# A change to a kernel

A Trainium2 kernel in Tile. Each change is traced through the code before it is run; then its result is given, and at the end why.

## The inputs

From the reference program:

~~~python
D_MODEL = 2048
BATCH = 1
SEQ = 256
DEPTH = 1
DEC_BATCH = 8
DEC_SEQ = 1
PAST_LEN = 256
PAGE_SIZE = 128
N_HEADS = 8
HEAD_DIM = 128
KV_HEADS = 2
HPG = N_HEADS // KV_HEADS
ATTN_DIM = N_HEADS * HEAD_DIM
KV_DIM = KV_HEADS * HEAD_DIM
POOL_DIM = D_MODEL - ATTN_DIM
POOL_WINDOWS = (2, 4, 8, 16)
POOL_GROUPS = len(POOL_WINDOWS)
POOL_GW = POOL_DIM // POOL_GROUPS
POOL_BUF = max(POOL_WINDOWS) - 1
N_BRANCH = 3
PROJ_DIM = ATTN_DIM + 2 * N_BRANCH * KV_DIM + N_BRANCH * N_HEADS + POOL_DIM
ROT_DIM = HEAD_DIM // 4
ROPE_THETA = 500000.0
CMP_LEN = 32
CMP_STRIDE = 16
CMP_HID = HEAD_DIM
SEL_BLOCK = 64
SEL_TOPK = 16
WINDOW = 512
WIN_QBLK = 128
SEL_QBLK = 64
D_FF = 4 * D_MODEL
EPS = 1e-6
SCALE = HEAD_DIM ** -0.5
FORCE_SCORE = 1e4
NEG_INF = -1e30
kernel_name = 'nsa_pool_hybrid_step'
_drawn_inputs = setup_inputs
def setup_inputs(seed: int = 0) -> dict:
    key = jax.random.key(seed)
    ks = jax.random.split(key, 24)
    f32 = jnp.float32
    nrm = lambda k, shape, scale: jax.random.normal(k, shape, f32) * scale
    gain = lambda k: 1.0 + 0.05 * jax.random.normal(k, (DEPTH, D_MODEL), f32)
    n_pages = PAST_LEN // PAGE_SIZE
    n_used = DEC_BATCH * n_pages
    n_phys = n_used + max(1, n_used // 4)
    wb = min(WINDOW, PAST_LEN)
    page_table = jax.random.permutation(ks[5], n_phys)[:n_used].reshape(DEC_BATCH, n_pages).astype(jnp.int32)
    return {
        'x_prompt': nrm(ks[0], (BATCH, SEQ, D_MODEL), 1.0),
        'x_sample': nrm(ks[1], (DEC_BATCH, DEC_SEQ, D_MODEL), 1.0),
        'cache_kv': nrm(ks[2], (DEPTH, n_phys, PAGE_SIZE, 4, KV_HEADS, HEAD_DIM), 1.0),
        'state_win_kv': nrm(ks[3], (DEPTH, DEC_BATCH, wb, 2, KV_HEADS, HEAD_DIM), 1.0),
        'state_pool': nrm(ks[4], (DEPTH, DEC_BATCH, POOL_BUF, POOL_DIM), 1.0),
        'page_table': page_table,
        'norm_mix_pre': gain(ks[6]),
        'w_in': nrm(ks[7], (DEPTH, D_MODEL, PROJ_DIM), D_MODEL ** -0.5),
        'cmp_pos_k': nrm(ks[8], (DEPTH, CMP_LEN, HEAD_DIM), 0.1),
        'cmp_w1_k': nrm(ks[9], (DEPTH, CMP_LEN * HEAD_DIM, CMP_HID), (CMP_LEN * HEAD_DIM) ** -0.5),
        'cmp_w2_k': nrm(ks[10], (DEPTH, CMP_HID, HEAD_DIM), CMP_HID ** -0.5),
        'cmp_pos_v': nrm(ks[11], (DEPTH, CMP_LEN, HEAD_DIM), 0.1),
        'cmp_w1_v': nrm(ks[12], (DEPTH, CMP_LEN * HEAD_DIM, CMP_HID), (CMP_LEN * HEAD_DIM) ** -0.5),
        'cmp_w2_v': nrm(ks[13], (DEPTH, CMP_HID, HEAD_DIM), CMP_HID ** -0.5),
        'pool_w': nrm(ks[14], (DEPTH, POOL_GROUPS, POOL_GW, POOL_GW), POOL_GW ** -0.5),
        'pool_scale': 0.5 + 0.1 * jax.random.normal(ks[15], (DEPTH, POOL_DIM), f32),
        'w_o': nrm(ks[16], (DEPTH, D_MODEL, D_MODEL), D_MODEL ** -0.5),
        'norm_mix_post': gain(ks[17]),
        'norm_mlp_pre': gain(ks[18]),
        'w_up': nrm(ks[19], (DEPTH, D_MODEL, D_FF), D_MODEL ** -0.5),
        'w_down': nrm(ks[20], (DEPTH, D_FF, D_MODEL), D_FF ** -0.5),
        'norm_mlp_post': gain(ks[21]),
    }
def setup_inputs(seed=0):
    import zlib
    import numpy as np
    out = dict(_drawn_inputs(seed))
    spreads = {}
    factors = {'cmp_pos_k': 8.0}
    for name, (base, spread) in spreads.items():
        noise = np.random.default_rng([zlib.crc32(name.encode()), seed]).standard_normal(out[name].shape)
        drawn = base * np.exp(spread * noise) if base else spread * noise
        out[name] = __import__('jax').numpy.asarray(drawn.astype(out[name].dtype))
    for name, factor in factors.items():
        out[name] = (out[name] * factor).astype(out[name].dtype)
    return out
~~~

## The kernel

This version passes the check below. Parts that the changes do not touch are left out, as marked.

~~~python
from contextlib import ExitStack
import numpy as np
import concourse.bass as bass
import concourse.tile as tile
from concourse import mybir
from concourse._compat import with_exitstack
F32 = mybir.dt.float32
F32R = mybir.dt.float32r
I32 = mybir.dt.int32
AF = mybir.ActivationFunctionType
ALU = mybir.AluOpType
AX = mybir.AxisListType
D = 2048
SEQ = 256
NB = 8
T = SEQ + NB
HD = 128
NH = 8
KT = D // 128
# ... lines 20 to 24 left out
EPS = 1e-6
# ... lines 26 to 39 left out
def _constants():
    c = np.zeros((128, NCST), np.float32)
    def put(name, a):
        o, w = _OFF[name]
        a = np.asarray(a, np.float32)
        c[:a.shape[0], o:o + w] = a.reshape(a.shape[0], w)
# ... lines 46 to 56 left out
    tq = np.arange(256).reshape(2, 128)
    ok = (n16[None, None, :] < NCMP) & (16 * n16[None, None, :] + 31 <= tq[:, :, None])
# ... lines 59 to 67 left out
    cg, cb, cc = col // 128, (col // 16) % 8, col % 16
# ... lines 69 to 81 left out
    for i, w in enumerate(POOLW):
# ... lines 83 to 91 left out
def nsa_pool_step(ctx: ExitStack, tc: tile.TileContext, ins, outs):
# ... lines 93 to 97 left out
    def pool(stack, name, bufs, side="left", **kw):
        return stack.enter_context(tc.tile_pool(name=name, bufs=bufs, side=side, reuse_waits="tile", **kw))
    PS = bass.MemoryType.PSUM
    const = pool(ctx, "const", 1)
# ... lines 102 to 106 left out
    def pmain():
        return ps_main.tile([128, 512], F32, name="pm", tag="pm")
    def pmisc():
        return ps_misc.tile([128, 512], F32, name="px", tag="px")
    def pacc(tag):
        return ps_acc.tile([128, 512], F32, name="pa", tag=tag)
    cs = const.tile([128, NCST], F32, name="cs")
# ... lines 114 to 121 left out
    h_hi = hp.tile([128, KT, T], F32R, name="h_hi")
    h_lo = hp.tile([128, KT, T], F32R, name="h_lo")
    xT = big.tile([128, KT, T], F32, name="xT", tag="X")
    allk = list(range(KT))
    plan, raws, halves = [], {}, {}
    done = {"dma": 0, "conv": 0}
    more = {"from": 0, "to": 0}
    def chunk(src, a, b):
        plan.append((src, a, b))
        return len(plan) - 1
    def dma_to(n):
        while done["dma"] < min(n, len(plan)):
            i = done["dma"]
            src, a, b = plan[i]
            raw = wp.tile([128, 2048], F32, name="raw", tag="raw")
            dst = raw[:, :a * b].rearrange("p (a b) -> p a b", a=a)
            if i == 0:
                for h in range(2):
                    s_ = slice(h * (a // 2), (h + 1) * (a // 2))
                    nc.sync.dma_start(dst[:, s_], src[:, s_])
            else:
                nc.sync.dma_start(dst, src)
            raws[i] = raw
            done["dma"] += 1
    def conv_to(h, held=None):
        while done["conv"] <= min(h, 2 * len(plan) - 1):
            i, j = divmod(done["conv"], 2)
            dma_to(i + 1)
            _, a, b = plan[i]
# ... lines 151 to 153 left out
            if more["from"] <= h_ < more["to"]:
                t_ = more["tiles"][(h_ - more["from"]) // 2]
                o = 2048 * ((h_ - more["from"]) % 2)
# ... lines 157 to 161 left out
            def low(wl=wl, r=r, wh=wh):
                nc.vector.tensor_tensor(wl, r, wh.bitcast(F32), op=ALU.subtract)
            if held is None:
                low()
            else:
                held.append(low)
# ... lines 168 to 171 left out
    def mm3(out, wh, wl, xh, xl, first, last):
        nc.tensor.matmul(out, wh, xh, start=first, stop=False)
        nc.tensor.matmul(out, wh, xl, start=False, stop=False)
        nc.tensor.matmul(out, wl, xh, start=False, stop=last)
# ... lines 176 to 178 left out
    def linear(chunks, xh, xl, evac, before=None, held=None):
        ps = [pmain() for _ in range(4)]
        n = len(chunks)
        for ci, (c, k0) in enumerate(chunks):
            for h in range(2):
                if before:
                    before(2 * ci + h)
                hh = 2 * c + h
                conv_to(hh + 1)
                wh, wl = halves.pop(hh)
                for m in range(4):
                    s = slice(m * 128, (m + 1) * 128)
                    for k in range(2):
                        kk = k0 + 2 * h + k
                        mm3(ps[m][:, :T], wh[:, k, s], wl[:, k, s], xh[:, kk, :], xl[:, kk, :],
                            ci == 0 and h == 0 and k == 0, ci == n - 1 and h == 1 and k == 1)
                    if m == 0:
                        conv_to(hh + 2, held if ci == n - 1 and h == 1 else None)
                    if ci == n - 1 and h == 1:
                        evac(m, ps[m])
                    yield
# ... lines 200 to 204 left out
    def tick():
# ... lines 206 to 208 left out
        for _, _, fn in due:
            fn()
    def flush():
        while waiting:
            tick()
    def run(main, fill=None, ratio=1.0):
        acc_ = 0.0
        for _ in main:
            tick()
            acc_ += ratio
            while fill is not None and acc_ >= 1.0:
                acc_ -= 1.0
                if next(fill, "end") == "end":
                    fill = None
    def idle(n):
        for _ in range(n):
            yield
    def chain(*gens):
        for g_ in gens:
            yield from g_
    def drain(gen):
        for _ in gen:
            pass
    def merge(a, b, na, nb):
        ea = eb = 0.0
        live = {"a": a, "b": b}
        while live:
            k = "a" if ("b" not in live or ("a" in live and ea / na <= eb / nb)) else "b"
            if next(live[k], "end") == "end":
                del live[k]
                continue
            if k == "a":
                ea += 1
            else:
                eb += 1
            yield
# ... lines 245 to 247 left out
    z_kvw = lin_plan(w_in, 0, 2048, allk)
    z_u0 = lin_plan(w_in, 0, 2584, allk)
# ... lines 250 to 255 left out
    o_pool = [lin_plan(w_o, 0, 512 * q, list(range(8, 16))) for q in range(4)]
    o_attn = [lin_plan(w_o, 0, 512 * q, list(range(8))) for q in range(4)]
    NFC = DFF // 128 // FFC
    ups, downs = [], []
    for fc in range(NFC):
        ups.append([lin_plan(w_up, 0, fc * FFC * 128 + 512 * q, allk) for q in range(FFC // 4)])
        downs.append([lin_plan(w_down, fc * FFC * 128, 512 * q, list(range(FFC))) for q in range(4)])
# ... lines 263 to 284 left out
    pt_i = const.tile([1, 16], I32, name="pt_i")
# ... lines 286 to 289 left out
    for t_, src in ((pes[0], pos_k), (pes[1], pos_v), (w2t[0], w2_k), (w2t[1], w2_v)):
        nc.sync.dma_start(t_, src[0])
    ones = const.tile([128, 128], F32, name="ones")
    nc.vector.memset(ones, 1.0)
    warm = const.tile([1, 2], F32, name="warm")
    nc.vector.memset(warm, 1.0)
    nc.scalar.activation(warm[:, 0:1], warm[:, 1:2], AF.Sqrt)
    ss = const.tile([128, 10], F32, name="ss")
    nc.vector.memset(ss, 0.0)
    gains = const.tile([128, 72], F32, name="gains")
    g1, g2, g3, g4, gsc = (gains[:, 0:16], gains[:, 16:32], gains[:, 32:48], gains[:, 48:64], gains[:, 64:72])
    def gain_columns(a, b):
        pg = pacc("pP")
# ... lines 303 to 313 left out
    def x_parts(j):
        for k in range(2):
            kt = 2 * j + k
            nc.scalar.activation(h_hi[:, kt, :], xT[:, kt, :], AF.Copy, scale=g1[:, kt:kt + 1])
        for k in range(2):
            kt = 2 * j + k
            nc.vector.scalar_tensor_tensor(h_lo[:, kt, :], xT[:, kt, :], g1[:, kt:kt + 1],
                                           h_hi[:, kt, :].bitcast(F32), op0=ALU.mult, op1=ALU.subtract)
    def x_squares(c):
        for i in range(2):
            src = xr[c // 2][:, c % 2, i, :]
            nc.scalar.activation(src, src, AF.Square, accum_out=ss[:, 4 * i + c:4 * i + c + 1])
    x_transposes(0)
    gain_columns(0, 16)
    pxs = pacc("pS")
    nc.tensor.transpose(pxs[:, :128], xs_rows, ident)
    nc.vector.tensor_copy(xT[:, :, SEQ:T], pxs[:, :128].rearrange("p (t c) -> p c t", t=NB))
    conv_to(0)
    x_parts(0)
    conv_to(1)
    x_transposes(1)
    x_parts(1)
# ... lines 336 to 350 stand in the diff
        nc.vector.memset(s2[:, 2:3], 1.0)
        yield
        pr2 = pmisc()
# ... lines 354 to 360 stand in the diff
            w = 128 if i < 2 else NB
            nc.vector.tensor_scalar(dg[:, i * 128:i * 128 + w], ident[:, :w], rtok[:, i:i + 1], None, op0=ALU.mult)
        yield from idle(3)
        pr = pmisc()
        nc.tensor.matmul(pr[:, :T], ones, dg, start=True, stop=True)
        nc.vector.tensor_copy(rB, pr[:, :T])
        gain_columns(16, 72)
        yield
        nc.gpsimd.tensor_tensor(zc[:, 0:2, :], zc[:, 0:2, :], rB[:, None, :].to_broadcast([128, 2, T]), op=ALU.mult)
        nc.gpsimd.tensor_tensor(zc[:, 2:4, :], zc[:, 2:4, :], rB[:, None, :].to_broadcast([128, 2, T]), op=ALU.mult)
        yield
    zq = [zp.tile([128, 4, T], F32, name=f"zq{i}") for i in range(2)]
# ... lines 373 to 375 left out
    zw = zp.tile([128, 4, T], F32, name="zw")
    def z_evac(dst):
        def f(m, ps):
            nc.vector.tensor_tensor(dst(m), ps[:, :T], rB, op=ALU.mult)
        return f
    half_swap = list(range(16, 32)) + list(range(16))
    cosb, sinb = C("cos", 32), C("sin", 32)
    def rope(v, sw=None, eng=nc.gpsimd):
        if sw is None:
            sw = tp.tile([128, 2, T], F32, name="sw", tag="sm", bufs=2)[:32]
        nc.vector.stream_shuffle(sw, v, half_swap)
        eng.tensor_tensor(sw, sw, sinb[:, None, :].to_broadcast([32, 2, T]), op=ALU.mult)
        nc.vector.tensor_tensor(v, v, cosb[:, None, :].to_broadcast([32, 2, T]), op=ALU.mult)
        eng.tensor_tensor(v, v, sw, op=ALU.add)
    pages = []
    def load_pages():
        for j in range(16):
            pages.append(nc.sync.value_load(pt_i[0:1, j:j + 1], min_val=0, max_val=cache.shape[1] - 1))
    def page_rows(dst, b, page, slot):
        nc.sync.dma_start(dst, cache[0, bass.ds(pages[2 * b + page], 1), :, slot].rearrange("o p g d -> p (o g d)"))
    gw = tp.tile([128, KT, 32], F32, name="gw", tag="gw", bufs=1)
    G = const.tile([128, 3, 24], F32, name="G")
    def gates():
        nc.vector.tensor_tensor(gw, gw, g1[:, :, None].to_broadcast([128, KT, 32]), op=ALU.mult)
# ... lines 400 to 409 left out
        for i, (a, n) in enumerate(((0, 128), (128, 128), (256, 8))):
# ... lines 411 to 413 left out
            nc.vector.tensor_scalar(G[:n, i, :], G[:n, i, :], 1.0, None, op0=ALU.add)
            nc.vector.reciprocal(G[:n, i, :], G[:n, i, :])
# ... lines 416 to 419 left out
    def split(dst_h, dst_l, src):
        nc.scalar.activation(dst_h, src, AF.Copy)
        nc.vector.tensor_tensor(dst_l, src, dst_h.bitcast(F32), op=ALU.subtract)
# ... lines 423 to 426 left out
    cmp_loaded = ([], [])
    def cmp_load(slot):
        b = len(cmp_loaded[slot])
        if b < NB:
            rows = tp.tile([128, 2, 256], F32, name="rows", tag="s2", bufs=5)
            for page in range(2):
                page_rows(rows[:, page, :], b, page, slot)
            cmp_loaded[slot].append(rows)
    def cmp_rows(slot, pe, Rh, Rl):
        nc.gpsimd.memset(Rh[:, :, NCOL:RC].bitcast(F32), 0.0)
        nc.gpsimd.memset(Rl[:, :, NCOL:RC].bitcast(F32), 0.0)
        while len(cmp_loaded[slot]) < 4:
            cmp_load(slot)
        yield from idle(6 if slot else 2)
        pp = pmisc()
        nc.tensor.transpose(pp[:, :32], pe, ident[:32, :32])
        o = [r[:, :, 288:290].rearrange("p r h -> p h r") for r in (Rh, Rl)]
        split(o[0], o[1], pp[:, :32].rearrange("p (h r) -> p h r", h=2))
        yield
        for b in range(NB):
            cmp_load(slot)
            rows = cmp_loaded[slot][b]
            pp = pmisc()
            for g in range(2):
                for page in range(2):
                    o = g * 256 + page * 128
                    nc.tensor.transpose(pp[:, o:o + 128], rows[:, page, g * 128:(g + 1) * 128], ident)
            o = [r[:, :, 0:256].rearrange("p r (g x) -> p g x r", g=2)[:, :, 16 * b:16 * b + 16, :] for r in (Rh, Rl)]
            split(o[0], o[1], pp.rearrange("p (g x r) -> p g x r", g=2, r=16))
            yield
    def cmp_prompt(Rh, Rl, zt):
        for g in range(2):
            c0 = 256 + 16 * g
            o = [r[:, :, c0:c0 + 16].rearrange("p r c -> p c r") for r in (Rh, Rl)]
            split(o[0], o[1], zc[:, zt + g, 0:SEQ].rearrange("p (c r) -> p c r", r=16))
            yield
    def cmp_hidden(chunks, Rh, Rl, res):
        ph = pacc("pP")
        for c in range(2):
            for h in range(2):
                hh = 2 * chunks[c] + h
                conv_to(hh + 1)
                wh, wl = halves.pop(hh)
# ... lines 470 to 479 left out
    def cmp_out(slot, w2s, ph):
# ... lines 481 to 484 left out
        nc.vector.tensor_scalar(hx, ph[:, :288], pb, None, op0=ALU.add)
        k0 = -2.0 * (2.0 / np.pi) ** 0.5
        nc.gpsimd.tensor_tensor(hu, hx, hx, op=ALU.mult)
        nc.gpsimd.tensor_scalar(hu, hu, 0.044715 * k0, k0, op0=ALU.mult, op1=ALU.add)
        nc.gpsimd.tensor_tensor(hu, hu, hx, op=ALU.mult)
        nc.gpsimd.tensor_scalar(hu, hu, 80.0, None, op0=ALU.min)
        yield from idle(5)
        nc.scalar.activation(hu, hu, AF.Exp)
        yield from idle(2)
        nc.vector.tensor_scalar(hu, hu, 1.0, None, op0=ALU.add)
        nc.vector.reciprocal(hu, hu)
        nc.vector.tensor_tensor(hx, hx, hu, op=ALU.mult)
        yield from idle(5)
        po = pmisc()
        if slot == 0:
# ... lines 500 to 517 left out
    def v_rows():
        tiles = [zvs[:, 0, :], zvs[:, 1, :], zw[:, 2, :], zw[:, 3, :]]
        for i in range(3):
# ... lines 521 to 524 left out
            dst = vrows[:, i] if i < 2 else vnew
            nc.vector.tensor_copy(dst, pp[:n].rearrange("p (a d) -> p a d", a=4))
            if i < 2:
                nc.gpsimd.dma_start(kv_p[0, 0, s, 3], dst[:, 0:2, :])
                nc.gpsimd.dma_start(win_p[0, 0, s, 1], dst[:, 2:4, :])
            else:
                nc.gpsimd.dma_start(kv_s[0, :, 0, 3], dst[:, 0:2, :])
                nc.gpsimd.dma_start(win_s[0, :, 255, 1], dst[:, 2:4, :])
            yield
    def k_rows(stage):
        for which in range(2):
            if which == 0:
                tiles = [zc[:, m, :] for m in range(4)]
            else:
                tiles = [kx[:, 0, 16:], kx[:, 1, 16:], zw[:, 0, :], zw[:, 1, :]]
# ... lines 540 to 562 left out
    def pool_diff(u, q):
        for cc in range(2):
# ... lines 565 to 568 left out
            while sh < w:
                nxt = tp.tile([128, 2, 272], F32, name="nxt", tag="sm", bufs=2)
                lo = 2 * sh - 1
                nc.gpsimd.tensor_tensor(nxt[:, :, lo:272], cur[:, :, lo:272], cur[:, :, lo - sh:272 - sh], op=ALU.add)
# ... lines 573 to 580 left out
            nc.vector.scalar_tensor_tensor(d[:, :, SEQ:T], uu[:, :, 272:272 + NB], 1.0 / w - 1.0,
                                           pu[:, :16].rearrange("p (k b) -> p k b", k=2), op0=ALU.mult, op1=ALU.add)
            yield
            nc.vector.scalar_tensor_tensor(d[:, :, 0:SEQ], cur[:, :, 16:272], 1.0 / w, uu[:, :, 16:272],
                                           op0=ALU.mult, op1=ALU.subtract)
            nc.vector.tensor_tensor(d[:, :, 0:16], cur[:, :, 16:32],
                                    C("inv")[:, None, 16 * c:16 * c + 16].to_broadcast([128, 2, 16]), op=ALU.mult)
            nc.vector.tensor_tensor(d[:, :, 0:16], d[:, :, 0:16], uu[:, :, 16:32], op=ALU.subtract)
            dh = tp.tile([128, 2, T], F32R, name="dh", tag="s2", bufs=5)
            dl = tp.tile([128, 2, T], F32R, name="dl", tag="s2", bufs=5)
# ... lines 591 to 601 left out
    def pool_map(ch, q):
        for cc in range(2):
# ... lines 604 to 606 left out
            wh, wl = halves.pop(hh)
            dh, dl = dpart[c]
            for e in range(2):
                ps = pmain()
# ... lines 611 to 614 left out
                def evac(j=j, ps=ps):
                    nc.scalar.activation(cc_hi[:, 8 + j, :], ps[:, :T], AF.Copy, scale=gsc[:, j:j + 1])
                    nc.vector.scalar_tensor_tensor(cc_lo[:, 8 + j, :], ps[:, :T], gsc[:, j:j + 1],
                                                   cc_hi[:, 8 + j, :].bitcast(F32), op0=ALU.mult, op1=ALU.subtract)
# ... lines 619 to 622 left out
    def scores(g, i, st):
# ... lines 624 to 630 left out
        def expo(e, j):
            s4 = slice(4 * j, 4 * j + 4)
            nc.vector.tensor_reduce(nmx[:, s4], e, axis=AX.X, op=ALU.max, negate=True)
            nc.vector.tensor_scalar(nmx[:, s4], nmx[:, s4], 1e29, SCALE if j else 1.0, op0=ALU.min, op1=ALU.mult)
            if j == 0:
                nc.vector.tensor_tensor(e, e, nmx[:, s4, None].to_broadcast([128, 4, 16]), op=ALU.add)
# ... lines 637 to 645 left out
        for e, kmat, width, mk in ((eS, kx[:, g, 0:16 + w], 16 + w, mask), (None, zw[:, g, 0:w], w, mask[:, 16:])):
# ... lines 647 to 651 left out
            for h0 in range(0, 4, hb):
                pS = pmisc()
                pv = pS[:, :hb * width].rearrange("p (h k) -> p h k", h=hb)
                for h in range(hb):
                    nc.tensor.matmul(pv[:, h, :], zq[g][:, h0 + h, qs], kmat, start=True, stop=True)
                nc.vector.tensor_tensor(e[:, h0:h0 + hb, :], pv, mk[:, None, :].to_broadcast([128, hb, width]),
                                        op=ALU.add)
                yield
            if e is eS:
                fs = expo(e[:, :, 0:16], 0) + expo(e[:, :, 16:], 1)
            else:
                fs = expo(e, 2)
            yield
            for f in fs:
                f()
                yield
        yield from idle(3 if i else 1)
        nc.vector.tensor_reduce(den[:, 0:4], eS[:, :, 0:16], axis=AX.X, op=ALU.add)
        nc.vector.tensor_scalar(den, den, 1e-30, None, op0=ALU.max)
        nc.vector.reciprocal(den, den)
        nc.vector.tensor_tensor(den.rearrange("p (b h) -> p b h", b=3), den.rearrange("p (b h) -> p b h", b=3),
                                G[:, i, 12 * g:12 * g + 12].rearrange("p (h b) -> p b h", b=3), op=ALU.mult)
        for j, e in enumerate((eS[:, :, 0:16], eS[:, :, 16:], eW)):
            eng = nc.gpsimd if j == 2 else nc.vector
            eng.tensor_tensor(e, e, den[:, 4 * j:4 * j + 4, None].to_broadcast([128, 4, e.shape[2]]), op=ALU.mult)
        yield from idle(2)
    def values(g, i, st):
        qs = slice(i * 128, (i + 1) * 128)
# ... lines 680 to 685 left out
        po = pacc("pP")
        n = len(parts)
        pend = None
        def pv(j, pT):
            _, kw, lhsT = parts[j]
            nc.tensor.matmul(po, lhsT, pT[:kw], start=j == 0, stop=j == n - 1)
        for j, (e, kw, _) in enumerate(parts):
# ... lines 693 to 709 left out
    def prompt_attn(g):
        for i in range(2):
            st = {}
            a = scores(g, i, st)
            if not carry:
                yield from a
            else:
                yield from merge(a if i else chain(idle(5), a), carry.pop(), 16, 12 if not i else 7)
            carry.append(values(g, i, st))
    def sample_attn():
# ... lines 720 to 736 left out
        for _ in range(2):
            load()
        qs = ap.tile([128, 64], F32, name="qs", tag="qs", bufs=1)
        for g in range(2):
            nc.vector.tensor_copy(qs[:, 32 * g:32 * g + 32].rearrange("p (b h) -> p b h", b=8),
                                  zq[g][:, :, SEQ:T].rearrange("p h b -> p b h"))
# ... lines 743 to 747 left out
        nc.vector.tensor_tensor(gr[:, 0, :], pw_[:, :24], C("gsel"), op=ALU.mult)
        nc.vector.tensor_tensor(gr[:, 1, :], pw_[:, :24], C("gselc"), op=ALU.mult)
        gs = ap.tile([128, 2], F32, name="gs", tag="gs", bufs=1)
        nc.vector.tensor_reduce(gs, gr, axis=AX.X, op=ALU.add)
        st = ap.tile([128, 8], F32, name="st", tag="st", bufs=1)
        yield
        def soft(e, n, j):
            nc.vector.tensor_reduce(st[:n, j:j + 1], e, axis=AX.X, op=ALU.max, negate=True)
            nc.vector.tensor_scalar(st[:n, j:j + 1], st[:n, j:j + 1], SCALE, None, op0=ALU.mult)
            nc.scalar.activation(e, e, AF.Exp, bias=st[:n, j:j + 1], scale=SCALE, accum_out=st[:n, j + 1:j + 2])
            yield
            nc.vector.reciprocal(st[:n, j + 1:j + 2], st[:n, j + 1:j + 2])
            nc.vector.tensor_tensor(st[:n, j + 1:j + 2], st[:n, j + 1:j + 2], gs[:n, j // 2:j // 2 + 1], op=ALU.mult)
            nc.vector.tensor_scalar(e, e, st[:n, j + 1:j + 2], None, op0=ALU.mult)
            yield
        pS = pmisc()
        nc.tensor.matmul(pS[:64, :256], qs, kcS, start=True, stop=True)
        ec = ap.tile([64, 256], F32, name="ec64", tag="es_s", bufs=1)
        nc.vector.tensor_tensor(ec, pS[:64, :256], C("c64", 64), op=ALU.add)
        yield
        yield from soft(ec, 64, 2)
        pS = pacc("pS")
        pend = None
        def score(b, br, kt_):
            for g in range(2):
                p0 = 32 * (2 * br + g)
                nc.tensor.matmul(pS[p0:p0 + 32, 0:256], qm[:, g, 32 * b:32 * b + 32], kt_[:, g * 256:(g + 1) * 256],
# ... lines 775 to 808 left out
        pN = pmisc()
        for br in range(2):
            for g in range(2):
                p0 = 32 * (2 * br + g)
                nc.tensor.matmul(pN[p0:p0 + 32, 0:8], qs[:, 32 * g:32 * g + 32],
                                 zw[:, g, SEQ:T] if br else kx[:, g, 16 + SEQ:], start=True, stop=True)
        es = ap.tile([128, T], F32, name="es_s", tag="es_s", bufs=1)
        nc.scalar.activation(es[:, 0:256], pS[:, 0:256], AF.Copy)
        nc.vector.tensor_tensor(es[:, 256:T], pN[:, 0:8], C("smask"), op=ALU.add)
        yield
        yield from soft(es, 128, 0)
        yield from idle(2)
        pp = pmisc()
        for c in range(2):
            nc.tensor.transpose(pp[:, c * 128:(c + 1) * 128], es[:, c * 128:(c + 1) * 128], ident)
        nc.tensor.transpose(pp[:8, 256:384], es[:, 256:T], ident)
        pts = ap1.tile([128, 384], F32, name="pts", tag="pT", bufs=4)
        nc.vector.tensor_copy(pts[:, 0:256], pp[:, 0:256])
        nc.vector.tensor_copy(pts[:8, 256:384], pp[:8, 256:384])
        ptn = pts[:8, 256:384]
        po = pacc("pS")
        load()
        load()
        for c in range(2):
            nc.vector.tensor_copy(ptm.rearrange("p a (b c) -> p a b c", c=36)[:, :, :, 0:4],
                                  pts[:, c * 128:(c + 1) * 128].rearrange("p (a b h) -> p a b h", a=4, b=8))
            yield
            for b in range(NB):
                if b % 2 == 0:
                    load()
                r = loaded[NB * (1 + c) + b]
                for br in range(2):
                    for g in range(2):
                        a = 2 * br + g
                        nc.tensor.matmul(po[32 * a:32 * a + 32, :128], ptm[:, a, 32 * b:32 * b + 32],
                                         r[:, 2 * (b % 2) + br, g * 128:(g + 1) * 128],
                                         start=b == 0 and c == 0, stop=False)
                if b % 2:
# ... lines 847 to 859 left out
    def u_tile(q):
        def f(m):
            if m == 0:
                u[q] = tp.tile([128, 4, 16 + T], F32, name="u", tag="u", bufs=1)
                nc.gpsimd.memset(u[q][:, :, 0:16], 0.0)
            return u[q][:, m, 16:16 + T]
        return f
    def z_first(h):
        if h + 2 < KT // 2:
            x_transposes(h + 2)
            x_parts(h + 2)
        if h in (2, 4, 6, 7):
            x_squares((h - 1) // 2)
    def start_loads():
        load_pages()
        nc.gpsimd.memset(gw, 0.0)
        nc.sync.dma_start(gw[:, :, 0:24], w_in[0, :, 2560:2584].rearrange("(k p) f -> p k f", p=128))
        nc.sync.dma_start(sp[:120], st_pool.rearrange("o b j c -> (o b j) c"))
        for _ in range(4):
            cmp_load(0)
        yield
    def raw_evac(m, ps):
        nc.vector.tensor_copy(zc[:, m, :], ps[:, :T])
    def rope_quantum(v):
        rope(v)
        yield
    run(linear(z_kvc, h_hi, h_lo, raw_evac, before=z_first), chain(idle(20), start_loads()), 1.0)
    R = cmp_tiles()
    fill = chain(first_norm(), rope_quantum(zc[:32, 0:2, :]), cmp_rows(0, pes[0], *R), cmp_prompt(*R, 0))
    run(linear(z_kvs, h_hi, h_lo, z_evac(lambda m: kx[:, m, 16:] if m < 2 else zvs[:, m - 2, :])), fill, 0.95)
    drain(fill)
    rope(kx[:32, :, 16:])
    res = []
    run(cmp_hidden(ck, *R, res))
    R = cmp_tiles()
    fill = chain(cmp_out(0, w2t[0], res[0]), cmp_rows(1, pes[1], *R), cmp_prompt(*R, 2), gates())
    run(linear(z_kvw, h_hi, h_lo, z_evac(lambda m: zw[:, m, :])), fill, 0.75)
    rope(zw[:32, 0:2, :])
    fill = chain(fill, v_rows())
    run(linear(z_u0, h_hi, h_lo, z_evac(u_tile(0))), fill, 0.6)
    drain(fill)
    res = []
    run(cmp_hidden(cv, *R, res))
    cc_hi = big.tile([128, KT, T], F32R, name="cc_hi", tag="C0")
    cc_lo = big.tile([128, KT, T], F32R, name="cc_lo", tag="C1")
    fill = chain(cmp_out(1, w2t[1], res[0]), pool_diff(u[0], 0))
    run(linear(z_u1, h_hi, h_lo, z_evac(u_tile(1))), fill, 0.85)
    drain(fill)
    run(pool_map(p_0, 0))
    fill = chain(idle(2), pool_diff(u[1], 1))
    run(linear(z_q0, h_hi, h_lo, z_evac(lambda m: zq[0][:, m, :])), fill, 0.5)
    drain(fill)
    run(pool_map(p_1, 1))
    rope(zq[0][:32, 0:2, :], eng=nc.vector)
    rope(zq[0][:32, 2:4, :])
# ... lines 915 to 917 left out
    fill = chain(idle(7), prompt_attn(0))
    run(linear(z_q1, h_hi, h_lo, z_evac(lambda m: zq[1][:, m, :])), fill, 1.4)
    hst.close()
    mp = pool(ctx, "mp", 1)
    mT = mp.tile([128, KT, T], F32, name="mT", tag="M")
    ap = pool(ast, "ap", 2, side="right")
    qm = ap.tile([128, 2, 288], F32, name="qm", tag="qm", bufs=1)
    nc.gpsimd.memset(qm, 0.0)
    ptm = ap.tile([128, 4, 288], F32, name="ptm", tag="ptm", bufs=1)
    nc.gpsimd.memset(ptm, 0.0)
    for k, eng in enumerate((nc.vector, nc.gpsimd)):
        rope(zq[1][:32, 2 * k:2 * k + 2, :], ap.tile([128, 2, T], F32, name="sw", tag="sw", bufs=1)[:32], eng)
    def o_first(q):
        def f(m, ps):
            nc.scalar.activation(mT[:, 4 * q + m, :], ps[:, :T], AF.Copy)
        return f
    def last_values():
        yield from carry.pop()
    fill = merge(chain(fill, prompt_attn(1), last_values()), sample_attn(), 54, 56)
    run(chain(*[linear(o_pool[q], cc_hi, cc_lo, o_first(q)) for q in range(4)]), fill, 1.6)
    drain(fill)
    nc.scalar.activation(warm[:, 0:1], warm[:, 1:2], AF.Sqrt)
    ast.close()
    tq = pool(ctx, "tq", 3)
    h2p = pool(ctx, "h2p", 1)
    h2h = h2p.tile([128, KT, T], F32R, name="h2h")
    h2l = h2p.tile([128, KT, T], F32R, name="h2l")
    def new_acc(tag):
        a = tq.tile([128, T], F32, name="acc", tag=tag, bufs=1)
        nc.gpsimd.memset(a, 0.0)
        return a
    def square(src):
        sq = tq.tile([128, T], F32, name="sq", tag="sq", bufs=4)
        nc.scalar.activation(sq, src, AF.Square)
        return sq
    def accumulate(a, sq):
        nc.gpsimd.tensor_tensor(a, a, sq, op=ALU.add)
    acc0, acc1 = new_acc("acc0"), new_acc("acc1")
    last = {"sq": []}
    def o_evac(q):
        def f(m, ps):
            j = 4 * q + m
            nc.vector.tensor_tensor(mT[:, j, :], mT[:, j, :], ps[:, :T], op=ALU.add)
            def sq():
                t_ = square(mT[:, j, :])
                if j < KT - 3:
                    later(1, lambda: accumulate(acc0, t_))
                else:
                    last["sq"].append(t_)
            later(1, sq)
        return f
    def feature_norm(parts, banks, b2, gap=0):
        cols = [b[:, i:i + 1] for i, b in enumerate(banks)]
        if len(banks) > 1:
            for k, p in enumerate(parts):
                for o, a in zip(cols, (0, 128, T - 128)):
                    nc.tensor.matmul(o, p[:, a:a + 128], ones[:, 0:1], start=k == 0, stop=k == len(parts) - 1)
        else:
            cols = [banks[0][:, i:i + 1] for i in range(3)]
            for o, a in zip(cols, (0, 128, T - 128)):
# ... lines 978 to 990 stand in the diff
            nc.vector.tensor_scalar(dg[:, i * 128:i * 128 + w], ident[:, 128 - w:], r[:, i:i + 1], None, op0=ALU.mult)
        yield
        yield from idle(gap)
        nc.tensor.matmul(b2[:, :T], ones, dg, start=True, stop=True)
        yield
    held = []
    run(chain(*[linear(o_attn[q], cc_hi, cc_lo, o_evac(q), held=held if q == 3 else None) for q in range(4)]))
    more["from"] = 2 * ups[0][0][0][0] + 2
    more["to"] = more["from"] + 4
    more["tiles"] = [big.tile([128, 4096], F32R, name=f"xc{i}", tag=f"C{i}") for i in range(2)]
    fill = k_rows(lambda: tq.tile([128, 2, T], F32, name="so", tag="so").rearrange("p a b -> p (a b)")[:, :512])
    flush()
    for low in held:
        low()
    next(fill)
    next(fill)
    pr2 = pacc("pP")
    norm = feature_norm((acc0, *last["sq"]), [pmain() for _ in range(3)], pr2)
    next(norm)
    next(fill)
    next(fill)
    conv_to(more["from"])
    drain(norm)
    drain(fill)
    zst.close()
    rB2 = pr2[:, :T]
    steps = {}
    def h2_step(s):
        if s < KT:
            t_ = tq.tile([128, T], F32, name="t_", tag="t_")
            nc.vector.scalar_tensor_tensor(t_, mT[:, s, :], g2[:, s:s + 1], rB2, op0=ALU.mult, op1=ALU.mult)
            eng = nc.vector if s < 2 or s % 2 else nc.gpsimd
            eng.tensor_tensor(xT[:, s, :], xT[:, s, :], t_, op=ALU.add)
        k = s - 1
        if 0 <= k < KT:
            nc.scalar.activation(h2h[:, k, :], xT[:, k, :], AF.Copy, scale=g3[:, k:k + 1])
            steps[k] = square(xT[:, k, :])
        k = s - 2
        if 0 <= k < KT:
            nc.vector.scalar_tensor_tensor(h2l[:, k, :], xT[:, k, :], g3[:, k:k + 1],
                                           h2h[:, k, :].bitcast(F32), op0=ALU.mult, op1=ALU.subtract)
            accumulate(acc1, steps.pop(k))
    m2 = mp.tile([128, KT, T], F32, name="m2", tag="M")
    rB3 = const.tile([128, T], F32, name="rB3", tag="rB")
    def h2_before(j):
        if j == 0:
            for s_ in range(6):
                h2_step(s_)
        for s_ in (2 * j + 6, 2 * j + 7):
            h2_step(s_)
    def second_norm():
        p2 = pacc("pP")
        yield from feature_norm((acc1,), [pacc("pS")], p2, 2)
        nc.vector.tensor_copy(rB3, p2[:, :T])
        yield
    rows = {}
    def y_rows():
        yp = pool(ctx, "yp", 1, side="right")
        rows["y"] = yp.tile([128, 2, D], F32, name="yrow")
        rows["o"] = yp.tile([128, 2, D], F32, name="orow")
        for kt in range(0, KT, 2):
            pp = pmisc()
            for k in range(2):
                for i in range(2):
                    nc.tensor.transpose(pp[:, i * 256 + k * 128:i * 256 + (k + 1) * 128],
# ... lines 1056 to 1058 left out
    def shift_rows():
        n = 255 * 512 // 16
        for b in range(NB):
            o = [bass.AP(tensor=t.tensor, offset=t.offset + (b * 256 + r0) * 512, ap=[[n, 16], [1, n]])
                 for t, r0 in ((win_s, 0), (st_win, 1))]
# ... lines 1064 to 1071 left out
    def out_rows():
        while True:
            if todo:
                j = todo.pop(0)
# ... lines 1076 to 1081 left out
    for fc in range(NFC):
        ah = big.tile([128, FFC, T], F32R, name="ah", tag="C0")
        al = big.tile([128, FFC, T], F32R, name="al", tag="C1")
        def a_evac(q):
            def f(m, ps):
                j = 4 * q + m
                t_ = tq.tile([128, T], F32, name="t_", tag="t_")
                nc.vector.scalar_tensor_tensor(t_, ps[:, :T], 0.0, rB3, op0=ALU.max, op1=ALU.mult)
                def parts():
                    sq = square(t_)
                    nc.scalar.activation(ah[:, j, :], sq, AF.Copy)
                    later(1, lambda: nc.vector.tensor_tensor(al[:, j, :], sq, ah[:, j, :].bitcast(F32),
# ... lines 1094 to 1096 left out
        fill = None
        for q in range(FFC // 4):
            first = fc == 0 and q == 0
            if first:
                fill = chain(idle(23), second_norm())
            if fc == 0 and q == 1:
                fill = y_rows()
            if fc == 1 and q == 0:
                fill = shift_rows()
            run(linear(ups[fc][q], h2h, h2l, a_evac(q), before=h2_before if first else None), fill,
                1.0 if first else 0.26)
        if fc == LAST:
            acc2 = new_acc("acc0")
            last["sq"] = []
        def d_evac(q):
            def f(m, ps):
# ... lines 1113 to 1116 left out
                nc.vector.tensor_tensor(m2[:, j, :], m2[:, j, :], ps[:, :T], op=ALU.add)
                if fc == LAST:
                    def sq():
                        t_ = square(m2[:, j, :])
                        if j < KT - 3:
                            later(1, lambda: accumulate(acc2, t_))
                        else:
                            last["sq"].append(t_)
                        def gain():
                            nc.vector.tensor_scalar(m2[:, j, :], m2[:, j, :], g4[:, j:j + 1], None, op0=ALU.mult)
                            later(2, lambda: todo.append(j))
                        later(1, gain)
                    later(1, sq)
            return f
        rows_fill = out_rows()
        for q in range(4):
            run(linear(downs[fc][q], ah, al, d_evac(q)), rows_fill if fc == LAST else fill, 0.3)
            if q == 0:
                flush()
    flush()
    pr = pacc("pP")
    parts = (acc2, *last["sq"])
    for i in range(3):
        for k, a in enumerate(parts):
            lhsT, rhs, o = (a[:, i * 128:(i + 1) * 128], ones[:, 0:1], slice(i, i + 1)) if i < 2 else \
# ... lines 1142 to 1148 stand in the diff
    nc.gpsimd.tensor_tensor(ts, m2[:, :, SEQ:T], rr[:, None, 2:10].to_broadcast([128, KT, NB]), op=ALU.mult)
    tt = tq.tile([128, 128], F32, name="tt", tag="t_")
    nc.gpsimd.tensor_tensor(tt.rearrange("p (t c) -> p c t", c=KT), ts, xT[:, :, SEQ:T], op=ALU.add)
    pp = pmisc()
    nc.tensor.transpose(pp[:, :128], tt, ident)
    os_ = tq.tile([128, 128], F32, name="os_", tag="so")
    nc.scalar.activation(os_, pp[:, :128], AF.Copy)
    nc.scalar.dma_start(y_s.rearrange("b o (c p) -> (b o c) p", p=128), os_)
    for c in range(4):
        for i in range(2):
            s = slice(c * 512, (c + 1) * 512)
            if c == 1:
                nc.scalar.activation(rows["o"][:, i, s], rows["o"][:, i, s], AF.Copy, scale=rr[:, i:i + 1])
                nc.gpsimd.tensor_tensor(rows["o"][:, i, s], rows["o"][:, i, s], rows["y"][:, i, s], op=ALU.add)
            else:
                nc.vector.scalar_tensor_tensor(rows["o"][:, i, s], rows["o"][:, i, s], rr[:, i:i + 1],
                                               rows["y"][:, i, s], op0=ALU.mult, op1=ALU.add)
# ... lines 1166 to 1172 left out
def kernel(**inputs):
    import concourse.bacc as _bacc
    from concourse.bass_utils import run_bass_kernel_spmd as _run
    nc = _bacc.Bacc("TRN2", target_bir_lowering=False, num_devices=1)
    arrays, ins, outs = {}, [], []
    for name in _INS:
        a = np.ascontiguousarray(inputs[name])
        arrays[f"in_{name}"] = a
        ins.append(nc.dram_tensor(f"in_{name}", a.shape, mybir.dt.from_np(a.dtype), kind="ExternalInput").ap())
    arrays["in_const"] = _constants()
    ins.append(nc.dram_tensor("in_const", (128, NCST), F32, kind="ExternalInput").ap())
    for i, shape in enumerate(_OUTS):
        outs.append(nc.dram_tensor(f"out_{i}", shape, F32, kind="ExternalOutput").ap())
# ... lines 1186 to 1189 left out
~~~

## The check

Each version is built for the chip and then run in the instruction-level simulator with its race detector on. The run must end, and the outputs must be finite and agree with the reference within bounds. A version can fail by a data race, a semaphore race, a deadlock, NaN or inf, wrong values, a read of memory that it has not written, or a refusal by the build. The simulator fills memory that was never written with NaN and refuses most reads of bytes that still belong to an earlier tile. Tile gives a tile its slot at its first write; tiles of one tag take their slots in the order in which the code first writes them, while other ready work may be reordered; a deadlock over slots is found when the kernel is built.

## Change 1, to the kernel above

~~~diff
--- before.py
+++ after.py
@@ -336,15 +336,15 @@
     rB = const.tile([128, T], F32, name="rB", tag="rB")
     rtok = const.tile([128, 3], F32, name="rtok")
     nrtok = const.tile([128, 3], F32, name="nrtok")
-    def rstd_of(dst, src, v):
-        a, b = v
-        nc.vector.tensor_scalar(a, src, 1.0 / D, EPS, op0=ALU.mult, op1=ALU.add)
-        nc.scalar.activation(b, a, AF.Sqrt)
-        nc.vector.reciprocal(dst, b)
-        nc.vector.scalar_tensor_tensor(b, dst, -0.5, dst, op0=ALU.mult, op1=ALU.mult)
-        nc.vector.tensor_tensor(b, b, a, op=ALU.mult)
-        nc.vector.scalar_tensor_tensor(dst, b, 1.5, dst, op0=ALU.add, op1=ALU.mult)
-    rvs = const.tile([128, 2, 10], F32, name="rvs")
+    rv = const.tile([128, 10], F32, name="rv")
+    def rstd_of(dst, src):
+        n = dst.shape[1]
+        if isinstance(src, list):
+            for i, c in enumerate(src):
+                nc.vector.tensor_scalar(rv[:, i:i + 1], c, 1.0 / D, EPS, op0=ALU.mult, op1=ALU.add)
+        else:
+            nc.vector.tensor_scalar(rv[:, :n], src, 1.0 / D, EPS, op0=ALU.mult, op1=ALU.add)
+        nc.gpsimd.tensor_scalar(dst, rv[:, :n], -0.5, None, op0=ALU.pow)
     def first_norm():
         nc.scalar.activation(xs_rows, xs_rows, AF.Square, accum_out=ss[:, 8:9])
         s2 = tp.tile([128, 3], F32, name="s2t", tag="s2t", bufs=1)
@@ -354,7 +354,7 @@
         nc.tensor.matmul(pr2[:8, 0:1], C("tok16"), ss[:, 8:9], start=True, stop=True)
         nc.vector.tensor_reduce(s2[:, 0:2], ss[:, 0:8].rearrange("p (i c) -> p i c", i=2), axis=AX.X, op=ALU.add)
         nc.vector.tensor_copy(s2[:8, 2:3], pr2[:8, 0:1])
-        rstd_of(rtok, s2, (rvs[:, 0, 0:3], rvs[:, 1, 0:3]))
+        rstd_of(rtok, s2)
         nc.vector.tensor_scalar(nrtok, rtok, -1.0, None, op0=ALU.mult)
         dg = tp.tile([128, T], F32, name="dg", tag="hx", bufs=1)
         for i in range(3):
@@ -978,13 +978,7 @@
                 for k, p in enumerate(parts):
                     nc.tensor.matmul(o, p[:, a:a + 128], ones[:, 0:1], start=k == 0, stop=k == len(parts) - 1)
         r = tq.tile([128, 3], F32, name="r", tag="r3")
-        if len(banks) > 1:
-            r0 = tq.tile([128, 3], F32, name="r0", tag="r3")
-            for i, o in enumerate(cols):
-                nc.vector.tensor_copy(r0[:, i:i + 1], o)
-            rstd_of(r, r0, (rvs[:, 0, 0:3], rvs[:, 1, 0:3]))
-        else:
-            rstd_of(r, banks[0][:, 0:3], (rvs[:, 0, 0:3], rvs[:, 1, 0:3]))
+        rstd_of(r, cols if len(banks) > 1 else banks[0][:, 0:3])
         dg = tq.tile([128, T], F32, name="t_", tag="t_")
         for i in range(3):
             w = 128 if i < 2 else NB
@@ -1142,7 +1136,7 @@
                 (ones, a[:, SEQ:T], slice(2, 10))
             nc.tensor.matmul(pr[:, o], lhsT, rhs, start=k == 0, stop=k == len(parts) - 1)
     rr = const.tile([128, 10], F32, name="rr")
-    rstd_of(rr, pr[:, 0:10], (rvs[:, 0, :], rvs[:, 1, :]))
+    rstd_of(rr, pr[:, 0:10])
     while todo:
         next(rows_fill)
     ts = tq.tile([128, KT, NB], F32, name="ts", tag="so")
~~~

### Trace

1. The diff, hunk by hunk.
 - Hunk 1 drops `rvs` [128, 2, 10] from `const`, adds `rv` [128, 10] there, and rewrites `rstd_of`. The steps Sqrt on ScalarE, reciprocal and one Newton step on VectorE become one GpSimd `pow`. The source may now be a list of columns.
 - Hunk 2: the `first_norm` call becomes `rstd_of(rtok, s2)`, width 3.
 - Hunk 3: in `feature_norm`, `r0` (tag "r3") and its three copies go. Either the list `cols` or `banks[0][:, 0:3]` is passed.
 - Hunk 4: the final call becomes `rstd_of(rr, pr[:, 0:10])`, width 10.
 - No semaphore is written by hand, and no matmul is altered.

2. The arithmetic. The old code formed a = src/D + EPS, b = sqrt(a), dst = 1/b. It then set b = -0.5·dst², b = b·a, and dst = (b + 1.5)·dst. That is a Newton step towards a^-0.5. The new code writes `rv[:, i:i + 1]` or `rv[:, :n]` with `1.0 / D, EPS, op0=ALU.mult, op1=ALU.add`, which is the same a. It then writes `dst` by `op0=ALU.pow` with scalar -0.5. Are the operands of pow in the right order? `tensor_scalar` takes the tensor as the first operand, as in `mult` then `add` or `tensor_scalar(hu, hu, 80.0, None, op0=ALU.min)`. With no reversal asked for, it computes a to the power -0.5. For a = 4 this gives 0.5, as before. The target function is unchanged.

3. Can the base be zero, negative or NaN? In `first_norm` the source is `s2` [128, 3]. Columns 0 and 1 come from `tensor_reduce(s2[:, 0:2], ...)` over `ss[:, 0:8]`. Column 2 is 1.0 on every partition by `memset(s2[:, 2:3], 1.0)`, and partitions 0..7 are then overwritten from `pr2[:8, 0:1]`. `ss` starts with `memset(ss, 0.0)` and holds sums of squares. So all three columns are written on 128 partitions and are at least 0. After `+ EPS` the least base is 1e-6, whose result is 1000. No NaN arises here.

4. Hunk 3, the list branch. For the first `feature_norm` call, `banks` is `[pmain() for _ in range(3)]`, so `len(banks) > 1` and `cols = [b[:, i:i + 1] for i, b in enumerate(banks)]`, a Python list. `isinstance(src, list)` holds.
 - Trip i = 0 reads bank 0 column 0, i = 1 bank 1 column 1, i = 2 bank 2 column 2, each [128, 1], into `rv[:, 0:1]`, `rv[:, 1:2]`, `rv[:, 2:3]`.
 - Each column was written by a matmul with lhsT `p[:, a:a + 128]`, a = 0, 128, 136, so on all 128 partitions.
 - `n = dst.shape[1]` = 3, so pow reads exactly the three columns just written. The unwritten columns 3..9 of `rv` are not touched.

5. The single-bank branch. The `second_norm` call passes `[pacc("pS")]`, so `banks[0][:, 0:3]` is passed and not the list. Its columns 0..2 come from the `cols` of the else branch, again with a = 0, 128, 136. The AP is not a list, so one [128, 3] read of PSUM goes into `rv[:, :3]`. Shapes agree.

6. Hunk 4. Is `pr[:, 0:10]` fully written? For i = 0 and 1, lhsT is a 128-column slice and o is column i. For i = 2, `ones` is the stationary operand, rhs is `a[:, SEQ:T]` (8 columns) and o is `slice(2, 10)`, giving 128 partitions by 8. So 1 + 1 + 8 = 10 columns. `rr` is [128, 10], n = 10, and `rv[:, :10]` is the whole tile. This fits.

7. Does GpSimd reach PSUM? The Trainium skill's PSUM page says GpSimd cannot access PSUM at all, so this is the obvious danger of moving the root there. Every PSUM source (`cols`, `banks[0][:, 0:3]`, `pr[:, 0:10]`) is read by `nc.vector.tensor_scalar`, with one PSUM input and SBUF output. The GpSimd instruction reads only `rv` (pool `const`) and writes `rtok`, `r` or `rr`, from `const` and `tq`. Those tiles are SBUF, since neither pool is given `space=PS` at the printed uses. The suspicion closes on `nc.gpsimd.tensor_scalar(dst, rv[:, :n], ...)`.

8. Is `pow` permitted on GpSimd? The skill does not list ALU ops per engine. It does describe GpSimd's elementwise instructions as C++ loops on the Q7 cores, which makes an op such as pow plausible, and all operands are fp32. A residual risk of refusal remains, but no printed line shows one.

9. `rv` is shared by four norms. Sequence: VectorE writes `rv`, GpSimd reads it; later VectorE writes it again. These are RAW and WAR hazards on one tile, through different engines, and Tile tracks both by the access history and emits the waits. After pow, `nc.vector.tensor_scalar(nrtok, rtok, ...)` and the `dg` diagonals read `rtok`/`r` on VectorE, a cross-engine RAW on a tracked tile. In the last norm the readers are GpSimd (`rr[:, None, 2:10]`), ScalarE (`scale=rr[:, i:i + 1]`) and VectorE. The GpSimd pow followed by a GpSimd read of `rr` stays in the same partitions, so the skill's warning about different Q7 cores does not bite: core k wrote the partitions that core k reads.

10. Slots and waits that went. Tag "r3" in `tq` (bufs 3) was taken by `r` and `r0` in the first norm and `r` in the second; now it is `r` twice. Two slots suffice, so the removal cannot wait. The removed copies also released the three "pm" banks; now the three `tensor_scalar` reads release them at the same point in program order. `linear` takes four `pmain()` tiles only after `drain(norm)`, so those reads are already issued. PSUM bank use is unaltered.

11. Can GpSimd queue order close a cycle? The pow waits for VectorE, which waits for matmuls over `acc0` and `last["sq"]`. The last GpSimd producers of these are the `accumulate` calls, issued before `flush()` ends, so ahead of the pow. In `second_norm`, `accumulate(acc1, ...)` comes from `h2_step`, with s up to 17, reached by `h2_before` at j = 5 (2j + 7 = 17), while `idle(23)` holds the norm back. Each yield of `linear` is one of 64 (8 × 2 × 4 is 4 chunks × 2 halves × 4 for 16 k-tiles at 4 each, so 32).
 Correction: 4 chunks × 2 × 4 = 32 yields, and j = 5 begins after 20 of them, before trip 23. The matmuls over `acc1` therefore follow all accumulates.

12. Names. The three visible calls all use the new two-argument form, and no printed line still uses `rvs` or binds `rv` again. Left-out lines are stated untouched. `const` shrinks from 20 to 10 floats here, so space is no issue. The Sqrt warm-ups write only `warm[:, 0:1]` and remain harmless.

13. Accuracy. The old Newton step repaired the loose Sqrt table; pow on an fp32 base should be as close, and the same `a` feeds it. Nothing printed suggests a loss.

14. Weighing: no failing access was found. The riskiest new access is the GpSimd root on sums that originate in PSUM, and it closes because VectorE first writes `rv[:, i:i + 1]` or `rv[:, :n]` in SBUF. The only doubt left is a builder limit on `pow`. The forecast is a pass.

Verdict before the run: it passes the check (chance of passing: 90 in 100).

### Result

The version was refused by the build.

~~~text
AssertionError: tensor_scalar on nc.gpsimd: op0=pow and op1=bypass must each be one of bypass, add, subtract, mult, max, min, is_equal, is_gt, is_ge, is_le, is_lt, the Pool engine's TENSOR_SCALAR op set (neuron-cc: NCC_IXCG966 "Instruction engine check failed (Pool)"; a bit-vector op pair is a Vector-engine-only form there, NCC_IBIR766). not_equal and the bit-vector ops run on nc.vector.tensor_scalar; divide, pow, mod and abs_max on neither engine's tensor_scalar
  line 221, in run: if next(fill, "end") == "end":
  line 228, in chain: yield from g_
  line 357, in first_norm: rstd_of(rtok, s2)
  line 347, in rstd_of: nc.gpsimd.tensor_scalar(dst, rv[:, :n], -0.5, None, op0=ALU.pow)
~~~

## Why change 1 failed

Another version passed the same check. Against the failing version (the hunks that bear on the fault; 12 others are left out):

~~~diff
--- before.py
+++ after.py
@@ -336,15 +336,20 @@
     rB = const.tile([128, T], F32, name="rB", tag="rB")
     rtok = const.tile([128, 3], F32, name="rtok")
     nrtok = const.tile([128, 3], F32, name="nrtok")
-    rv = const.tile([128, 10], F32, name="rv")
+    rv = const.tile([128, 2, 10], F32, name="rv")
     def rstd_of(dst, src):
         n = dst.shape[1]
+        a, b = rv[:, 0, :n], rv[:, 1, :n]
         if isinstance(src, list):
             for i, c in enumerate(src):
-                nc.vector.tensor_scalar(rv[:, i:i + 1], c, 1.0 / D, EPS, op0=ALU.mult, op1=ALU.add)
+                nc.vector.tensor_scalar(a[:, i:i + 1], c, 1.0 / D, EPS, op0=ALU.mult, op1=ALU.add)
         else:
-            nc.vector.tensor_scalar(rv[:, :n], src, 1.0 / D, EPS, op0=ALU.mult, op1=ALU.add)
-        nc.gpsimd.tensor_scalar(dst, rv[:, :n], -0.5, None, op0=ALU.pow)
+            nc.vector.tensor_scalar(a, src, 1.0 / D, EPS, op0=ALU.mult, op1=ALU.add)
+        nc.scalar.activation(b, a, AF.Sqrt)
+        nc.vector.reciprocal(dst, b)
+        nc.vector.scalar_tensor_tensor(b, dst, -0.5, dst, op0=ALU.mult, op1=ALU.mult)
+        nc.vector.tensor_tensor(b, b, a, op=ALU.mult)
+        nc.vector.scalar_tensor_tensor(dst, b, 1.5, dst, op0=ALU.add, op1=ALU.mult)
     def first_norm():
         nc.scalar.activation(xs_rows, xs_rows, AF.Square, accum_out=ss[:, 8:9])
         s2 = tp.tile([128, 3], F32, name="s2t", tag="s2t", bufs=1)
~~~

The build stops at `nc.gpsimd.tensor_scalar(dst, rv[:, :n], -0.5, None, op0=ALU.pow)`. The deciding rule comes from the message: on `nc.gpsimd`, each op of `tensor_scalar` must be one of bypass, add, subtract, mult, max, min, is_equal, is_gt, is_ge, is_le or is_lt. Here `op1` is bypass, which is in the set, and `op0` is pow, which is not. The skill pages list no such set.

The traceback gives the order of events. `run` steps the fill generator, `chain` reaches `first_norm`, and its call `rstd_of(rtok, s2)` emits the first pow of the program. The assertion is raised as that instruction is created, so the calls in `feature_norm` and for `rr` are never reached. Shapes, memories and values play no part. The message adds that pow is on neither engine's `tensor_scalar`, so the same line on `nc.vector` would be refused too (not run).

The repair removes the pow line and restores `nc.scalar.activation(b, a, AF.Sqrt)`, `nc.vector.reciprocal(dst, b)` and the three VectorE Newton lines, with `rv` widened to [128, 2, 10] for `a` and `b`. That cures the fault, since no pow remains. The kernel before the change was protected by using those same instructions.

On a chip. The build refuses this version, so no program exists and nothing reaches a chip.

The trace in hindsight. Step 8 went wrong. It asked the right question and closed it with "which makes an op such as pow plausible, and all operands are fp32" and "no printed line shows one". That Q7 cores run C++ loops does not say that every ALU op has an instruction form there, and closing on the absence of a printed refusal is not evidence.

The printed code gave a warning, though not the rule: the GpSimd `tensor_scalar` calls shown use only mult, add and min, and the removed code took the root by `AF.Sqrt` and `nc.vector.reciprocal`. Pow is the one op that appears nowhere else in print. Step 14 kept the doubt but weighed it at about ten per cent.

Step 2 settled what pow computes without settling whether it may be issued. Step 11 also errs: it counts `last["sq"]` among sums whose last producers are GpSimd `accumulate` calls, but those tiles come from `nc.scalar.activation(sq, src, AF.Square)`. That slip did not affect the result.

To carry over. When a change gives an engine's `tensor_scalar` an ALU op used nowhere else in the kernel, check that op against the set that engine accepts before tracing the data. On `nc.gpsimd`, pow is outside that set, and the message excludes it on `nc.vector` as well.
